# Feed-forward down-projection: the first sixteen of its 22 K-blocks recast as a seven-product Strassen–Winograd multiply, with new weight units, operand forms and PSUM bank plan

A Trainium2 kernel in Tile, reviewed for correctness before it was run.

## The reference

~~~python
import math
import jax, jax.numpy as jnp
from jax import lax
import numpy as np
D_MODEL = 1024
BATCH = 1
SEQ = 512
DEPTH = 1
CHUNK = 64
H_A = 8
D_A = 64
H_I = 4
D_I = 64
TOPK_MAX = 256
SPARSE_Q_BLOCK = 32
H_B = 4
D_B = 64
DENSE_Q_BLOCK = 128
D_FF = ((8 * D_MODEL + 3 * 256 - 1) // (3 * 256)) * 256
RMS_EPS = 1e-6
MASK_VALUE = -1e30
W_QA = H_A * D_A
W_KA = H_A * D_A
W_VA = H_A * D_A
W_QB = H_B * 2 * D_B
W_KB = H_B * 2 * D_B
W_VB = H_B * 2 * D_B
W_QI = H_I * D_I
W_KI = D_I
W_WI = H_I
W_G = 2 * D_MODEL
_WIDTHS = [W_QA, W_KA, W_VA, W_QB, W_KB, W_VB, W_QI, W_KI, W_WI, W_G]
SPLITS = [int(v) for v in np.cumsum(_WIDTHS)[:-1]]
W_IN = int(sum(_WIDTHS))
kernel_name = 'hybrid_dsa_diffattn_gated_block'
def rms_norm(x, g):
    xf = x.astype(jnp.float32)
    y = xf * lax.rsqrt(jnp.mean(xf * xf, axis=-1, keepdims=True) + RMS_EPS)
    return (y * g.astype(jnp.float32)).astype(x.dtype)
def alibi_slopes(n):
    return jnp.asarray(2.0 ** (-8.0 * np.arange(1, n + 1) / n), dtype=jnp.float32)
def dsa_sparse_attention(q, k, v, q_idx, k_idx, w_idx):
    B, S = q.shape[0], q.shape[1]
    n_sel = min(TOPK_MAX, S // 4)
    nblk = S // SPARSE_Q_BLOCK
    slopes = alibi_slopes(H_A)
    key_chunk = jnp.arange(S) // CHUNK
    kif = k_idx.astype(jnp.float32)
    def to_blocks(a):
        return a.reshape((B, nblk, SPARSE_Q_BLOCK) + a.shape[2:]).swapaxes(0, 1)
    def block(args):
        i, qb, qib, wb = args
        t = i * SPARSE_Q_BLOCK + jnp.arange(SPARSE_Q_BLOCK)
        t_chunk = t // CHUNK
        admissible = key_chunk[None, :] <= t_chunk[:, None]
        logits = jnp.einsum('bqhd,bsd->bqhs', qib.astype(jnp.float32), kif)
        idx_score = jnp.einsum('bqh,bqhs->bqs', wb.astype(jnp.float32), jax.nn.relu(logits))
        idx_score = jnp.where(admissible[None], idx_score, -jnp.inf)
        _, sel = lax.top_k(idx_score, n_sel)
        valid = (sel // CHUNK) <= t_chunk[None, :, None]
        k_sel = jax.vmap(lambda kk, ii: kk[ii])(k, sel)
        v_sel = jax.vmap(lambda vv, ii: vv[ii])(v, sel)
        s = jnp.einsum('bqhd,bqkhd->bhqk', qb.astype(jnp.float32),
                       k_sel.astype(jnp.float32)) * (D_A ** -0.5)
        dist = jnp.abs(t[None, :, None] - sel).astype(jnp.float32)
        s = s - slopes[None, :, None, None] * dist[:, None]
        s = jnp.where(valid[:, None], s, MASK_VALUE)
        p = jax.nn.softmax(s, axis=-1)
        o = jnp.einsum('bhqk,bqkhd->bqhd', p, v_sel.astype(jnp.float32))
        return o.astype(q.dtype)
    out = lax.map(block, (jnp.arange(nblk), to_blocks(q), to_blocks(q_idx), to_blocks(w_idx)))
    return out.swapaxes(0, 1).reshape(B, S, H_A * D_A)
def differential_attention(q, k, v, lam, subln_g, lambda_init):
    B, S = q.shape[0], q.shape[1]
    nblk = S // DENSE_Q_BLOCK
    slopes = alibi_slopes(H_B)
    key_pos = jnp.arange(S)
    key_chunk = key_pos // CHUNK
    kf = k.astype(jnp.float32)
    vf = v.astype(jnp.float32)
    def block(args):
        i, qb = args
        t = i * DENSE_Q_BLOCK + jnp.arange(DENSE_Q_BLOCK)
        s = jnp.einsum('bqhmd,bshmd->bhmqs', qb.astype(jnp.float32), kf) * (D_B ** -0.5)
        dist = jnp.abs(t[:, None] - key_pos[None, :]).astype(jnp.float32)
        bias = -slopes[:, None, None, None] * dist[None, None]
        allowed = key_chunk[None, :] <= (t // CHUNK)[:, None]
        s = jnp.where(allowed, s + bias, MASK_VALUE)
        p = jax.nn.softmax(s, axis=-1)
        a = p[:, :, 0] - lam * p[:, :, 1]
        o = jnp.einsum('bhqs,bshe->bqhe', a, vf)
        o = rms_norm(o, subln_g) * (1.0 - lambda_init)
        return o.astype(q.dtype)
    qblk = q.reshape((B, nblk, DENSE_Q_BLOCK) + q.shape[2:]).swapaxes(0, 1)
    out = lax.map(block, (jnp.arange(nblk), qblk))
    return out.swapaxes(0, 1).reshape(B, S, H_B * 2 * D_B)
def setup_inputs(seed: int = 0) -> dict:
    key = jax.random.key(seed)
    ks = jax.random.split(key, 24)
    f32 = jnp.float32
    def w(k, shape, fan_in, gain=1.0):
        return jax.random.normal(k, shape, f32) * (gain * fan_in ** -0.5)
    def g(k, n):
        return 1.0 + 0.02 * jax.random.normal(k, (DEPTH, n), f32)
    return {
        'x': jax.random.normal(ks[0], (BATCH, SEQ, D_MODEL), f32),
        'c': jax.random.normal(ks[1], (BATCH, D_MODEL), f32),
        'w_ada': w(ks[2], (DEPTH, D_MODEL, 6 * D_MODEL), D_MODEL, 0.5),
        'b_ada': 0.02 * jax.random.normal(ks[3], (DEPTH, 6 * D_MODEL), f32),
        'norm1_g': g(ks[4], D_MODEL),
        'w_in': w(ks[5], (DEPTH, D_MODEL, W_IN), D_MODEL),
        'qn_a': g(ks[6], D_A),
        'kn_a': g(ks[7], D_A),
        'qn_b': g(ks[8], D_B),
        'kn_b': g(ks[9], D_B),
        'lam_q1': 0.1 * jax.random.normal(ks[10], (DEPTH, D_B), f32),
        'lam_k1': 0.1 * jax.random.normal(ks[11], (DEPTH, D_B), f32),
        'lam_q2': 0.1 * jax.random.normal(ks[12], (DEPTH, D_B), f32),
        'lam_k2': 0.1 * jax.random.normal(ks[13], (DEPTH, D_B), f32),
        'subln_g': g(ks[14], 2 * D_B),
        'w_up_a': w(ks[15], (DEPTH, H_A * D_A, D_MODEL), H_A * D_A),
        'w_up_b': w(ks[16], (DEPTH, H_B * 2 * D_B, D_MODEL), H_B * 2 * D_B),
        'w_o': w(ks[17], (DEPTH, D_MODEL, D_MODEL), D_MODEL),
        'norm2_g': g(ks[18], D_MODEL),
        'w_ff1': w(ks[19], (DEPTH, D_MODEL, D_FF), D_MODEL),
        'w_ff3': w(ks[20], (DEPTH, D_MODEL, D_FF), D_MODEL),
        'w_ff2': w(ks[21], (DEPTH, D_FF, D_MODEL), D_FF),
    }
def reference(x, c, w_ada, b_ada, norm1_g, w_in, qn_a, kn_a, qn_b, kn_b,
              lam_q1, lam_k1, lam_q2, lam_k2, subln_g, w_up_a, w_up_b, w_o,
              norm2_g, w_ff1, w_ff3, w_ff2):
    B, S = x.shape[0], x.shape[1]
    cs = jax.nn.silu(c)
    for l in range(DEPTH):
        lambda_init = 0.8 - 0.6 * math.exp(-0.3 * l)
        mod = cs @ w_ada[l] + b_ada[l]
        shift1, scale1, gate1, shift2, scale2, gate2 = jnp.split(mod, 6, axis=-1)
        h = rms_norm(x, norm1_g[l]) * (1.0 + scale1[:, None]) + shift1[:, None]
        proj = h @ w_in[l]
        qa, ka, va, qb, kb, vb, qi, ki, wi, gates = jnp.split(proj, SPLITS, axis=-1)
        qa = rms_norm(qa.reshape(B, S, H_A, D_A), qn_a[l])
        ka = rms_norm(ka.reshape(B, S, H_A, D_A), kn_a[l])
        va = va.reshape(B, S, H_A, D_A)
        y_a = dsa_sparse_attention(qa, ka, va, qi.reshape(B, S, H_I, D_I), ki, wi)
        qb = rms_norm(qb.reshape(B, S, H_B, 2, D_B), qn_b[l])
        kb = rms_norm(kb.reshape(B, S, H_B, 2, D_B), kn_b[l])
        vb = vb.reshape(B, S, H_B, 2 * D_B)
        lam = (jnp.exp(jnp.sum(lam_q1[l].astype(jnp.float32) * lam_k1[l].astype(jnp.float32)))
               - jnp.exp(jnp.sum(lam_q2[l].astype(jnp.float32) * lam_k2[l].astype(jnp.float32)))
               + lambda_init)
        y_b = differential_attention(qb, kb, vb, lam, subln_g[l], lambda_init)
        g_a, g_b = jnp.split(jax.nn.sigmoid(gates), 2, axis=-1)
        merged = g_a * (y_a @ w_up_a[l]) + g_b * (y_b @ w_up_b[l])
        x = x + gate1[:, None] * (merged @ w_o[l])
        h2 = rms_norm(x, norm2_g[l]) * (1.0 + scale2[:, None]) + shift2[:, None]
        ff = (jax.nn.silu(h2 @ w_ff1[l]) * (h2 @ w_ff3[l])) @ w_ff2[l]
        x = x + gate2[:, None] * ff
    return x
_drawn_inputs = setup_inputs
def setup_inputs(seed=0):
    import zlib
    import numpy as np
    out = dict(_drawn_inputs(seed))
    spreads = {}
    factors = {'norm1_g': 4.969,
     'qn_a': 8.0,
     'kn_a': 8.0,
     'qn_b': 8.0,
     'kn_b': 8.0,
     'lam_q1': 200.0,
     'lam_k1': 2.677,
     'lam_q2': 47.8,
     'lam_k2': 8.863,
     'subln_g': 24.622,
     'norm2_g': 8.0}
    for name, (base, spread) in spreads.items():
        noise = np.random.default_rng([zlib.crc32(name.encode()), seed]).standard_normal(out[name].shape)
        drawn = base * np.exp(spread * noise) if base else spread * noise
        out[name] = __import__('jax').numpy.asarray(drawn.astype(out[name].dtype))
    for name, factor in factors.items():
        out[name] = (out[name] * factor).astype(out[name].dtype)
    return out
~~~

## The kernel before

This version passed the check below.

Parts that the change does not touch are left out, as marked.

~~~python
import heapq
from contextlib import ExitStack, contextmanager
import numpy as np
import concourse.bass as bass
import concourse.tile as tile
from concourse import bass_isa, mybir
from concourse._compat import with_exitstack
F32 = mybir.dt.float32
BF16 = mybir.dt.bfloat16
F32R = mybir.dt.float32r
AF = mybir.ActivationFunctionType
ALU = mybir.AluOpType
AX = mybir.AxisListType
P = 128
S = 512
D = 1024
DFF = 2816
NB = 4
EPS = 1e-6
LAMBDA_INIT = 0.2
MASKED = -3.0e38
TAKEN = -3.4e38
BIG = 1.0e30
A_SLOPE = [2.0 ** -(h + 1) for h in range(8)]
B_SLOPE = [2.0 ** -(2 * (h + 1)) for h in range(4)]
C_T, C_SC, N_CST = 0, 512, 520
V_BS, V_BH, V_G1, V_BS2, V_BH2, V_G2, V_QA, V_KA, V_QB, V_KB, V_SUB, V_CC, V_EYE = 0, 8, 16, 24, 32, 40, 48, 49, 50, 51, 52, 53, 61
N_VEC = 61 + P
QUADS = ["qb0", "kb0", "vb0", "qb1", "kb1", "vb1", "qa0", "ka0", "va0", "qa1", "ka1", "va1"]
QCOL = {"qa": 0, "ka": 512, "va": 1024, "qb": 1536, "kb": 2048, "vb": 2560}
PROG = """scores s8 g0 qb1 vb0 B1 vb1 B0 g3 qa0 g13 g12 kb1 ka0 s9 s8 s9 B2 va0 s99 s8 qa1 g10 B3 g8 ka1 A2 A0 A3 va1
A1 l2 A4 A6 l2 g2 g9 g5 A5 l2 A7 u0 g1 l2 u1 k1 g11 k1 g14 k1 g7 k1 g15 k1 u2 k1 u3 k1 g4 k1 g6 u4 u5 u6 u7 l99 k99"""
PROG = PROG.split()
def _units():
    u = [("p", k) for k in range(8)]
    for w in PROG:
        if w in QUADS:
            u += [(w, 0), (w, 1)]
        elif w[0] == "g":
            u.append(("g", int(w[1:])))
        elif w[0] == "u":
            u.append(("up", int(w[1:])))
    u += [("o", k, h) for h in range(2) for k in range(4)]
    for j in range(22):
        u += [("f1", j), ("f3", j)]
    u += [("f2", j) for j in range(22)]
    return u
UNITS = _units()
UIX = {u: i for i, u in enumerate(UNITS)}
def _consts():
    c = np.zeros((P, N_CST), np.float32)
    p = np.arange(P)[:, None]
    u = np.arange(S)[None, :]
    t = np.abs(p + 384 - u).astype(np.float32)
    t[0:64, 448:512] = BIG
    c[:, C_T:C_T + S] = t
    for j in range(4):
        c[0:64, C_SC + j] = -0.125 / A_SLOPE[2 * j]
        c[64:128, C_SC + j] = -0.125 / A_SLOPE[2 * j + 1]
        c[:, C_SC + 4 + j] = -0.125 / B_SLOPE[j]
    return c
def _pack(inp):
    f = {k: np.asarray(v) for k, v in inp.items()}
    w_in = f["w_in"][0]
    def stat(w):
        k = w.shape[0] // P
        return w.reshape(k, P, w.shape[1]).transpose(1, 0, 2).reshape(P, -1)
    wun = np.zeros((len(UNITS), P, 1024), np.float32)
    for i, u in enumerate(UNITS):
        if u[0] == "p":
            w = w_in[128 * u[1]:128 * u[1] + 128]
            w = np.concatenate([w[:, 3072:3396], w[:, 1536:1792], w[:, 2048:2304]], axis=1)
        elif u[0] in QUADS:
            c = QCOL[u[0][:2]] + 256 * int(u[0][2])
            w = stat(w_in[512 * u[1]:512 * u[1] + 512, c:c + 256])
        elif u[0] == "g":
            c = 3396 + 128 * u[1]
            w = stat(w_in[:, c:c + 128])
        elif u[0] == "up":
            c = slice(128 * u[1], 128 * u[1] + 128)
            w = np.concatenate([stat(f["w_up_a"][0][:, c]), stat(f["w_up_b"][0][:, c])], axis=1)
        elif u[0] == "o":
            w = stat(f["w_o"][0][256 * u[1]:256 * u[1] + 256, 512 * u[2]:512 * u[2] + 512])
        elif u[0] == "f1":
            w = stat(f["w_ff1"][0][:, 128 * u[1]:128 * u[1] + 128])
        elif u[0] == "f3":
            w = stat(f["w_ff3"][0][:, 128 * u[1]:128 * u[1] + 128])
        elif u[0] == "f2":
            w = f["w_ff2"][0][128 * u[1]:128 * u[1] + 128, :]
        wun[i, :, :w.shape[1]] = w
    wa = f["w_ada"][0]
    sec = [wa[:, 1024 * i:1024 * i + 1024] for i in range(6)]
    ba = f["b_ada"][0].reshape(6, 1024)
    def tcol(i):
        return sec[i].T.reshape(8, P, 1024)
    adat = np.stack([np.stack([tcol(1), tcol(0)], axis=1), np.stack([tcol(4), tcol(3)], axis=1)])
    adar = np.stack([sec[2].reshape(8, P, 1024), sec[5].reshape(8, P, 1024)])
    vec = np.zeros((P, N_VEC), np.float32)
    def col(v):
        return v.reshape(8, P).T
    vec[:, V_BS:V_BS + 8] = col(ba[1])
    vec[:, V_BH:V_BH + 8] = col(ba[0])
    vec[:, V_G1:V_G1 + 8] = col(f["norm1_g"][0])
    vec[:, V_BS2:V_BS2 + 8] = col(ba[4])
    vec[:, V_BH2:V_BH2 + 8] = col(ba[3])
    vec[:, V_G2:V_G2 + 8] = col(f["norm2_g"][0])
    for c, n in ((V_QA, "qn_a"), (V_KA, "kn_a"), (V_QB, "qn_b"), (V_KB, "kn_b")):
        vec[:, c] = np.tile(f[n][0], 2)
    vec[:, V_SUB] = f["subln_g"][0]
    vec[:, V_CC:V_CC + 8] = col(f["c"][0])
    vec[:, V_EYE:] = np.eye(P, dtype=np.float32)
    return {
        "x": np.ascontiguousarray(f["x"][0]),
        "c": np.ascontiguousarray(f["c"]),
        "adat": np.ascontiguousarray(adat),
        "adar": np.ascontiguousarray(adar),
        "brow": np.ascontiguousarray(np.stack([ba[2], ba[5]])),
        "vec": vec,
        "lam": np.stack([f[n][0] for n in ("lam_q1", "lam_k1", "lam_q2", "lam_k2")]).reshape(1, 256),
        "cst": _consts(),
        "wun": wun,
    }
W_MOVE, L_MOVE, S_MOVE = 250, -200, -100
ON_DVE = ('f1', 'f3', 'f2', 'p', 'o', 'up') + tuple(('g', j) for j in (14, 7, 15, 4, 6))
NRAW, NW, NT = 4, 3, 36
DMA_LAG = 2000.0
PE_SLACK = 300.0
FS = 2
DUP_POOL = ('kb0', 'kb1', 'ka0')
HA = 4, 4, 4, 1
XS = (0, 1, 2)
ADA_TAG = "pt"
PC, XE, IB, H_MOVE, GT = 4, 4, 8, 40, 1
LA = 2
NS, NSX, NPT = 4, 6, 4
AI = (0, 1, 2, 3)
BI = (0, 1, 2, 3)
# ... lines 138 to 161 left out
class Buf(Ref):
# ... lines 163 to 167 left out
    def real(self):
        if self.tile is None:
            self.tile = self.pool.tile(self.shape, F32, name=self.name, tag=self.tag)
# ... lines 171 to 177 left out
class Op:
    __slots__ = ("eng", "cost", "fn", "need", "then", "bufs", "new", "prio", "ready", "end", "lat", "start", "last", "seq", "table", "port")
class Order:
    HOP, FREE = 70.0, 200.0
    HOPS = {("PE", "PE"): 0, ("PE", "ACT"): 197, ("PE", "DVE"): 196, ("ACT", "ACT"): 153, ("ACT", "DVE"): 131, ("ACT", "PE"): 230,
            ("ACT", "POOL"): 159, ("DVE", "DVE"): 127, ("DVE", "ACT"): 128, ("DVE", "PE"): 256, ("DVE", "POOL"): 155,
            ("POOL", "DVE"): 60, ("POOL", "POOL"): 100, ("POOL", "PE"): 200, ("POOL", "ACT"): 100}
    BANKS = "mm", "sb", "tb"
    FIFO = ("raw", "whi", "wlo", "h", "m", "sx", "pt", "sb")
    def __init__(self):
        self.ops, self.shift = [], 0
    def op(self, eng, cost, fn, r=(), w=(), lat=0.0, also=(), after=(), table=None, port=False):
        o = Op()
        o.eng, o.cost, o.fn, o.lat = eng, cost, fn, lat
        o.prio = len(self.ops) + self.shift
        o.then, o.ready, o.end, o.last, o.seq = [], 0.0, None, None, len(self.ops)
        o.table, o.port = table, port
        deps, bufs = set(after), {}
        for x in r:
            deps.update(_hits(x.v.writes, x.key))
# ... lines 198 to 204 left out
        for x in r:
            for k in x.key if isinstance(x.key, frozenset) else (x.key,):
                x.v.reads.setdefault(k, []).append(o)
        for x in w:
            if x.key is None:
                x.v.writes, x.v.reads = {None: [o]}, {}
            else:
                for k in x.key if isinstance(x.key, frozenset) else (x.key,):
                    x.v.writes[k] = [o]
                    x.v.reads.pop(k, None)
        deps.discard(o)
        o.need = len(deps)
        for d in deps:
            d.then.append(o)
        for x in also:
            bufs[id(x)] = x
        o.bufs = list(bufs.values())
        for b in o.bufs:
            b.left += 1
        self.ops.append(o)
        return o
    @contextmanager
# ... lines 227 to 230 left out
    def plan(self, slots):
# ... lines 232 to 234 left out
        for o in self.ops:
            for b in o.bufs:
                if b.tag in line and id(b) not in seen:
                    seen.add(id(b))
                    line[b.tag].append((o.prio, id(b)))
        for t in line:
            line[t] = [i for _, i in sorted(line[t], key=lambda x: -x[0])]
# ... lines 242 to 250 left out
        while heap:
# ... lines 252 to 261 left out
            for e in engs:
# ... lines 263 to 305 left out
                n += 1
                heapq.heappush(heap, (pick.end + (self.HOP if e == "DMA" else self.FREE), n, "done", pick))
                n += 1
                for d in pick.then:
# ... lines 310 to 315 left out
                    if d.need == 0:
                        heapq.heappush(heap, (max(d.ready, now), n, "ready", d))
                        n += 1
        if len(out) != len(self.ops):
            stuck = [(e, x[3].prio, [b.name for b in x[3].bufs]) for e in engs for x in sorted(ready[e])[:4]]
            raise RuntimeError(f"no order at {now}: {stuck} {free}")
        return out, now
    def issue(self, slots):
        for o in self.plan(slots)[0]:
            o.fn()
@with_exitstack
def _body(ctx: ExitStack, tc: tile.TileContext, a, out):
    nc = tc.nc
    G = Order()
    pools, slots = {}, {}
    def pool(tag, shape, bufs, space=None):
        kw = {} if space is None else {"space": space}
        pools[tag] = (ctx.enter_context(tc.tile_pool(name="p" + tag, bufs=bufs, **kw)), shape)
        slots[tag] = bufs
    def new(tag, name):
        p, shape = pools[tag]
        return Buf(p, tag, shape, name)
    def pair(tag, name):
        if tag in ("m", "pt"):
            b = new(tag, name)
            return b[:, 0:512].k(0), b[:, 512:1024].k(1)
        return new(tag, name), new(tag, name)
    cpool = ctx.enter_context(tc.tile_pool(name="const", bufs=1))
    def const(n, name):
        return Buf(cpool, name, [P, n], name)
    pool("raw", [P, 1024], NRAW)
    pool("whi", [P, 1024], NW)
    pool("wlo", [P, 1024], NW)
    pool("h", [P, 8, 512], 2)
    pool("m", [P, 1024], 5)
    pool("t", [P, 512], NT)
    pool("s", [P, 512], NS)
    pool("sx", [P, 512], NSX)
    pool("pt", [P, 1024], NPT)
    pool("sm", [P, 16], 24)
    pool("mm", [P, 512], 4, bass.MemoryType.PSUM)
    pool("sb", [P, 512], 2, bass.MemoryType.PSUM)
    pool("tb", [P, 512], 2, bass.MemoryType.PSUM)
    exps = []
    def g(x):
        return x.get() if isinstance(x, Ref) else x
    def refs(*xs):
        return [x for x in xs if isinstance(x, Ref)]
    def act(o, i, n, f=AF.Copy, bias=None, scale=1.0, accum=None, also=(), after=()):
        def fn():
            if f == AF.Copy and bias is None and not isinstance(scale, Ref) and scale == 1.0:
                nc.scalar.copy(g(o), g(i))
            elif f == AF.Copy and bias is None:
                nc.scalar.mul(g(o), g(i), g(scale))
            else:
                kw = {}
# ... lines 372 to 376 left out
        table = f if f in (AF.Exp, AF.Sigmoid, AF.Silu) else None
        k, psum = len(refs(bias, scale, accum)), isinstance(i.v, Bank)
        op = G.op("ACT", (52 if psum else 94) + 0.833 * n + 93 * k, fn, refs(i, bias, scale), refs(o, accum), also=also,
                  after=exps if f == AF.Sigmoid else after, table=table)
        if f == AF.Exp:
            exps.append(op)
        return op
    def dve(n, fast, fn, r, w, k=0, two=()):
        G.op("DVE", 69 + (0.52 if fast else 1.04) * n + 61 * k, fn, refs(*r), refs(*w),
             port=bool(two) and not any(isinstance(x.v, Bank) for x in two))
    def sub(o, i, j, n):
        dve(n, False, lambda: nc.vector.tensor_sub(g(o), g(i), g(j)), (i, j), (o,), two=(i, j))
    def add(o, i, j, n):
        dve(n, False, lambda: nc.vector.tensor_add(g(o), g(i), g(j)), (i, j), (o,), two=(i, j))
    def mul(o, i, j, n):
        dve(n, False, lambda: nc.vector.tensor_mul(g(o), g(i), g(j)), (i, j), (o,), two=(i, j))
    def ts(o, i, s1, op0, n, s2=None, op1=None, fast=True):
        kw = {} if op1 is None else {"op1": op1}
        dve(n, fast, lambda: nc.vector.tensor_scalar(g(o), g(i), g(s1), g(s2), op0=op0, **kw), (i, s1, s2), (o,), len(refs(s1, s2)),
            (i,) if fast else ())
    def stt(o, i, s, j, op0, op1, n):
        dve(n, False, lambda: nc.vector.scalar_tensor_tensor(g(o), g(i), g(s), g(j), op0=op0, op1=op1), (i, s, j), (o,), len(refs(s)), (i, j))
    def padd(o, i, j, n):
        G.op("POOL", 147 + 2.106 * n, lambda: nc.gpsimd.tensor_add(g(o), g(i), g(j)), refs(i, j), refs(o), port=True)
    def ttr(o, i, j, scale, init, op0, op1, acc, n):
        dve(n, False, lambda: nc.vector.tensor_tensor_reduce(g(o), g(i), g(j), scale, init, op0, op1, g(acc)), (i, j), (o, acc), two=(i, j))
    def rsum(o, i, n):
        dve(n, False, lambda: nc.vector.tensor_reduce(g(o), g(i), axis=AX.X, op=ALU.add), (i,), (o,))
    def recip(o, i, n):
        dve(8 * n, False, lambda: nc.vector.reciprocal(g(o), g(i)), (i,), (o,))
# ... lines 407 to 409 left out
    def rstd(ssq, n, m):
        v, r = new("sm", "v")[:, 0:m], new("sm", "r")[:, 0:m]
        if n == 1:
            ts(v, ssq, EPS, ALU.add, m)
        else:
            ts(v, ssq, 1.0 / n, ALU.mult, m, EPS, ALU.add)
        rpow(r, v, m)
        return r
    def cp(o, i, n):
        return act(o.r(), i, n)
    def sb(o, i, hi, n):
        sub(o.r(), i, hi, n)
    def psub(o, i, hi, n):
        G.op("POOL", 147 + 2.106 * n, lambda: nc.gpsimd.tensor_sub(g(o.r()), g(i), g(hi)), (i, hi), (o,), port=True)
    def dma(o, src, kb, q="SP"):
        eng = {"SP": nc.sync, "ACT": nc.scalar, "POOL": nc.gpsimd}[q]
        G.op("DMA", max(300, kb * 2.55), lambda: eng.dma_start(g(o), src), (), (o,), lat=DMA_LAG)
    class Bank(Buf):
        def __init__(self, name, tag="mm"):
            super().__init__(pools[tag][0], tag, pools[tag][1], name)
            self.count = 0
        def mm(self, ap, lhsT, rhs, n):
            i = self.count
            self.count += 1
            G.op("PE", max(107, 13.4 + n / 2.4),
                 lambda: nc.tensor.matmul(g(ap), g(lhsT.r()), g(rhs.r()), start=i == 0, stop=i == self.count - 1), refs(lhsT, rhs), (ap,))
        def three(self, ap, wh, wl, mh, ml, n):
            self.mm(ap, wh, mh, n)
            self.mm(ap, wh, ml, n)
            self.mm(ap, wl, mh, n)
        def two(self, ap, q, qs, k, kl, ks, n):
            self.mm(ap, q[:, qs], k[:, ks], n)
            self.mm(ap, q[:, qs], kl[:, ks], n)
        def tr(self, ap, in_, idt):
            G.op("PE", 109, lambda: nc.tensor.transpose(g(ap), g(in_), g(idt)), refs(in_, idt), (ap,))
    cst = const(N_CST, "cst")
    vec = const(N_VEC, "vec")
    lamv = new("s", "lamv")[:, 0:256]
    ident, ones = vec[:, V_EYE:].k("eye"), const(P, "ones")
    toep = cst[:, C_T:C_T + S]
    mhalf = const(1, "mhalf")
    dve(1, True, lambda: nc.vector.memset(g(mhalf), -0.5), (), (mhalf,))
    raws, splits, nxt = {}, {}, [0]
    def load(u):
        if u[0] == "p":
            tq, ti = new("t", "praw"), new("t", "praw")
            dma(tq, a["wun"][UIX[u]][:, 324:836], 256)
            dma(ti[:, 0:324], a["wun"][UIX[u]][:, 0:324], 162)
            raws[u] = (ti[:, 0:324], tq)
            return
        t = new("raw", "raw")
        dma(t, a["wun"][UIX[u]], 512)
        raws[u] = (t, 1024)
    def split(u):
        if u not in raws:
            load(u)
        t, n = raws.pop(u)
        if u[0] == "f2" and u[1] >= 19:
            hi, lo = ([new("t", "f2") for _ in range(2)] for _ in range(2))
            for h in range(2):
                cp(hi[h], t[:, 512 * h:512 * h + 512], 512)
                sb(lo[h], t[:, 512 * h:512 * h + 512], hi[h], 512)
            splits[u] = hi, lo
            return
        hi = new("whi", "whi")
        if u[0] == "p":
            lo = new("wlo", "wlo")
            for x, c, m in ((n, slice(324, 836), 512), (t, slice(0, 324), 324)):
                cp(hi[:, c].k(m), x, m)
                (sb if "p" in ON_DVE else psub)(lo[:, c].k(m), x, hi[:, c].k(m), m)
            splits[u] = (hi, lo)
            return
        cp(hi[:, :n], t[:, :n], n)
        lo = new("wlo", "wlo")
        (sb if u[0] in ON_DVE or u in ON_DVE else psub)(lo[:, :n], t[:, :n], hi[:, :n], n)
        splits[u] = (hi, lo)
    def ahead(upto):
        upto = min(upto, len(UNITS))
        while nxt[0] < upto:
            u = UNITS[nxt[0]]
            with G.moved(-W_MOVE if nxt[0] > 16 else 0):
                (split_o if u[0] == "o" else split)(u)
            nxt[0] += 1
    def take(u):
        ahead(UIX[u] + 1 + (LA if u[0] != "p" or u[1] > 6 else 0))
        return splits.pop(u)
    crow = new("raw", "crow")
    dma(crow[0:1, :], a["c"], 4)
    xs = [new("m", "x") for _ in range(NB)]
    for t in range(XE):
        dma(xs[t], a["x"][t * P:(t + 1) * P, :], 512)
    csc = const(8, "csc")
    cs = new("m", "cs")
    dve(1, True, lambda: nc.vector.memset(g(ones), 1.0), (), (ones,))
    warm = new("sm", "warm")
    act(warm[0:1, 0:1], ones[0:1, 0:1], 1, AF.Silu)
    for h in range(2):
        b = Bank("cs", "tb")
        G.op("PE", 860, lambda b=b, h=h: nc.tensor.matmul(g(b), g(ones[0:1, :]), g(crow[0:1, 512 * h:512 * h + 512]), start=True, stop=True),
             (ones, crow), (b,))
        act(cs[:, 512 * h:512 * h + 512].k(h), b, 512, AF.Silu)
    dma(vec, a["vec"], 95)
    xr_ = {}
    for two in ((0, 1), (2, 3)):
        q, j = new("sm", "ssq"), [new("s", "junk").half() for _ in range(2)]
        act(j[0], xs[two[0]], 1024, AF.Square, scale=1.0 / 32, accum=q[:, 0:1].k(0))
        ttr(j[1], xs[two[1]], xs[two[1]], 1.0 / 1024, 0.0, ALU.mult, ALU.add, q[:, 1:2].k(1), 1024)
        r = rstd(q[:, 0:2], 1, 2)
        for i in range(2):
            xr_[two[i]] = r[:, i:i + 1]
    def scale_x(t):
        if t in XS:
            act(xs[t], xs[t], 1024, scale=xr_[t])
        else:
            ts(xs[t], xs[t], xr_[t], ALU.mult, 1024)
    for t in range(NB - 1):
        scale_x(t)
    mcol, acol, hcol = const(32, "mcol"), const(16, "acol"), const(16, "hcol")
    bs1 = const(16, "bs1")
    for s_, v0 in ((0, V_BS), (1, V_BS2)):
        ts(bs1[:, 8 * s_:8 * s_ + 8], vec[:, v0:v0 + 8], 1.0, ALU.add, 8)
    def one(c, j):
        return c[:, j:j + 1].k(j)
    def ada_col(s, cb):
        for i in range(2):
            w = new("raw" if s or i else ADA_TAG, "raw")
            dma(w, a["adat"][s][cb][i], 512)
            ttr(w, w, cs, 1.0, 0.0, ALU.mult, ALU.add, one(mcol, 16 * s + 2 * cb + i), 1024)
        k = 16 * s + 2 * cb
        bh, gn = ((V_BH, V_G1), (V_BH2, V_G2))[s]
        c = 8 * s + cb
        stt(one(acol, c), one(mcol, k), bs1[:, c:c + 1], vec[:, gn + cb:gn + cb + 1], ALU.add, ALU.mult, 1)
        add(one(hcol, c), one(mcol, k + 1), vec[:, bh + cb:bh + cb + 1], 1)
    hh, hl = new("h", "hh"), new("h", "hl")
    def hs_(x, k, n0=0, n1=512):
        if k == 0:
            w = 512 // PC
            return x[:, k, n0:n1].k(frozenset((0, p) for p in range(PC) if n0 < p * w + w and n1 > p * w))
        return x[:, k, n0:n1].k(k)
    def make_h(cb):
        b, f = Bank("xT", "tb"), new("t", "xT")
        pieces = PC if cb == 0 else 1
        n = 512 // pieces
        for p in range(pieces):
            for t in range(p * NB // pieces, (p + 1) * NB // pieces):
                b.tr(b[:, t * P:(t + 1) * P].k(p), xs[t][:, cb * P:(cb + 1) * P], ident)
            c = slice(p * n, p * n + n)
            act(f[:, c].k(p), b[:, c].k(p), n, AF.Identity, bias=one(hcol, cb), scale=one(acol, cb))
            h, l = (x[:, cb, c].k((0, p) if cb == 0 else cb) for x in (hh, hl))
            cast = cp(h, f[:, c].k(p), n)
            sb(l, f[:, c].k(p), h, n)
        return cast
    def stat_mm(bank, w, k, c=None, m=128, n0=0, n1=512, key=None):
        c = k * P if c is None else c
        ws = slice(c, c + m)
        bank.three(bank[:m, 0:n1 - n0], w[0][:, ws].k(key), w[1][:, ws].k(key), hs_(hh, k, n0, n1), hs_(hl, k, n0, n1), n1 - n0)
    def quad_mm(banks, w, k, t, w0=None, key=None):
        bank = banks[t // 2]
        c = (t % 2) * 256
        w0 = (k % 4) * 256 if w0 is None else w0
        ws = slice(w0, w0 + 256)
        n0 = t * P
        bank.three(bank[:, c:c + 256], hs_(hh, k, n0, n0 + P), hs_(hl, k, n0, n0 + P), w[0][:, ws].k(key), w[1][:, ws].k(key), 256)
    gk, gtmp, sub8 = const(8, "gk"), const(2, "gtmp"), const(1, "sub8")
    def make_gains():
        mul(gtmp[:, 0:1], vec[:, V_QA:V_QA + 1], vec[:, V_KA:V_KA + 1], 1)
        mul(gtmp[:, 1:2], vec[:, V_QB:V_QB + 1], vec[:, V_KB:V_KB + 1], 1)
        ts(gk[:, 0:4], cst[:, C_SC:C_SC + 4], gtmp[:, 0:1], ALU.mult, 4)
        ts(gk[:, 4:8], cst[:, C_SC + 4:C_SC + 8], gtmp[:, 1:2], ALU.mult, 4)
        ts(sub8, vec[:, V_SUB:V_SUB + 1], 1.0 - LAMBDA_INIT, ALU.mult, 1)
    store = {}
    HALF = slice(0, 64), slice(64, 128)
    def stack(out, b, n):
        for e in range(2):
            x = HALF[e]
            cp(out[e][x, :n].k(0), b[x, :n], n)
        for e in range(2):
            x, y = HALF[e], HALF[1 - e]
            sb(out[e][y, :n].k(1), b[x, :n], out[e][x, :n].k(0), n)
    def pcopy(o, i, n):
        G.op("POOL", 72 + 0.95 * n, lambda: nc.gpsimd.tensor_copy(g(o.r()), g(i.r())), refs(i), refs(o))
    def pzero(o, n, after):
        G.op("POOL", 72 + 0.82 * n, lambda: nc.gpsimd.memset(g(o), 0.0), (), (o,), after=after)
    def quad_out(name, banks):
        kind, br, n = name[0], name[1], int(name[2])
        if kind == "v":
            tl = []
            if br == "a":
                tl = [new("t", "va").rearrange("p (h x) -> p h x", h=4) for _ in range(NB)]
                src = [banks[t // 2][:, (t % 2) * 256:(t % 2) * 256 + 256].rearrange("p (h x) -> p h x", h=4) for t in range(NB)]
                for q in range(2):
                    for t in (2 * q, 2 * q + 1):
                        cp(tl[t][:, :, 0:64], src[t], 256)
                    for t in (2 * q, 2 * q + 1):
                        sb(tl[t][:, :, 64:128], src[t], tl[t][:, :, 0:64], 256)
            else:
                for q in range(2):
                    h, l = new("t", "vbh"), new("t", "vbl")
                    cp(h, banks[q], 512)
                    sb(l, banks[q], h, 512)
                    tl.append((h, l))
            store[name] = tl
            return
        ssq = new("sm", "qss")
        out = [[new("t", "qk") for _ in range(2 if kind == "q" else 4)] for _ in range(2)]
        for q in range(2):
            sq = new("s", "sq")
            squared = act(sq, banks[q], 512, AF.Square, also=out[0] + out[1])
            rsum(ssq[:, 8 * q:8 * q + 8].k(q), sq.rearrange("p (a b) -> p a b", b=64), 512)
        r = rstd(ssq, 64, 16)
# ... lines 620 to 837 left out
    def head_a(h):
# ... lines 839 to 863 left out
        if h % 2 == 1:
            yh, yl = new("t", "yah"), new("t", "yal")
            cp(yh, yf, 512)
            sb(yl, yf, yh, 512)
            yt["a", h // 2] = (yh, yl)
    def gate(j):
        w = take(("g", j))
        b = Bank("gate", "tb" if j == 0 and GT else "mm")
        for k in range(8):
            stat_mm(b, w, k)
        gate_out(j, b)
    merged = {}
    def up(m):
        wh, wl = take(("up", m))
        bs = []
        for i, br in enumerate("ab"):
            b = Bank("up")
            for k in range(4):
                yh, yl = yt[br, k]
                c = slice((4 * i + k) * P, (4 * i + k + 1) * P)
                b.three(b, wh[:, c], wl[:, c], yh, yl, 512)
            bs.append(b)
        for i in range(2):
            gt = gates[m + 8 * i]
            act(gt, gt, 512, AF.Sigmoid)
            mul(gt, bs[i], gt, 512)
        ga, gb = gates[m], gates[m + 8]
        add(ga, ga, gb, 512)
        h, l = new("t", "mh"), new("t", "ml")
        cp(h, ga, 512)
        sb(l, ga, h, 512)
        merged[m] = (h, l)
    accs = {}
    def ada_row(s, k):
        if k == 0:
            acc = new("m", "acc")
            accs[s] = acc
            G.op("POOL", 1200, lambda: nc.gpsimd.memset(g(acc), 0.0), (), (acc,))
            dma(acc[0:1, :], a["brow"][s:s + 1, :], 4)
        acc = accs[s]
        w = new("raw", "raw")
        dma(w, a["adar"][s][k], 512)
        stt(acc, w, csc[:, k:k + 1], acc, ALU.mult, ALU.add, 1024)
        if k == 7:
            gb = new("m", "gbc")
            h, l = new("whi", "acch"), new("wlo", "accl")
            cp(h, acc, 1024)
            sb(l, acc, h, 1024)
            for e in range(2):
                c = slice(512 * e, 512 * e + 512)
                b = Bank("acc", "tb")
                b.mm(b, ones, h[:, c], 512)
                b.mm(b, ones, l[:, c], 512)
                act(gb[:, c].k(e), b, 512)
            accs[s] = gb
    rounds = [(i, r) for i in range(1, NB) for r in range(17)]
    def select(n):
        for _ in range(n):
            if rounds:
                i, r = rounds.pop(0)
                with G.moved(S_MOVE):
                    if r < 16:
# ... lines 926 to 930 left out
    def ada_late(n):
        for _ in range(n):
            if late:
                k, s, j = late.pop(0)
                with G.moved(L_MOVE):
                    if k == "c":
# ... lines 937 to 939 left out
    def ada_cols(n):
        for _ in range(n):
            if late2:
                with G.moved(L_MOVE):
                    ada_col(1, late2.pop(0)[2])
    ohl = {}
    onum = [0]
    def split_o(u):
        load(u)
        t, _ = raws.pop(u)
        _, k, h = u
        if u in (("o", 0, 0), ("o", 1, 0)):
            raws[u] = (t, 1024)
            split(u)
            hi, lo = splits.pop(u)
            for kk in range(2):
                ohl[2 * k + kk, h] = (hi[:, kk * 512:kk * 512 + 512], lo[:, kk * 512:kk * 512 + 512])
            return
        for kk in range(2):
            i = onum[0]
            onum[0] += 1
            tag = "pt" if i < 4 else ("sx" if i < 7 else "t")
            hi, lo = pair(tag, "wo")
            cp(hi, t[:, kk * 512:kk * 512 + 512], 512)
            (sb if "o" in ON_DVE else psub)(lo, t[:, kk * 512:kk * 512 + 512], hi, 512)
            ohl[2 * k + kk, h] = (hi, lo)
    for w in PROG:
        if w in QUADS:
            quad(w)
        elif w == "scores":
            for i in range(1, NB):
                scores(i)
        else:
            {"s": select, "A": head_a, "B": head_b, "g": gate, "u": up, "l": ada_late, "k": ada_cols}[w[0]](int(w[1:]))
    ahead(UIX[("o", 3, 1)] + 1)
    h2h, h2l = new("h", "h2h"), new("h", "h2l")
    x2 = {}
    for t in range(NB):
        xr = new("m", "xr")
        dma(xr, a["x"][t * P:(t + 1) * P, :], 512)
        ss, s1 = new("sm", "x2s"), new("sm", "x2q")
        for h in range(2):
            b = Bank("wo", "mm")
            for k in range(8):
                mh, ml = merged[k]
                ts_ = slice(t * P, (t + 1) * P)
                oh, ol = ohl[k, h]
                b.three(b, mh[:, ts_], ml[:, ts_], oh, ol, 512)
            xn = new("t", "x2")
            hs = slice(512 * h, 512 * h + 512)
            mul(xn, b, accs[0][:, hs], 512)
            add(xn, xn, xr[:, hs].k(h), 512)
            x2[t, h] = xn
            act(xr[:, hs].k(h), xn, 512, AF.Square, accum=ss[:, h:h + 1].k(h))
        add(s1[:, 0:1], ss[:, 0:1], ss[:, 1:2], 1)
        r = rstd(s1[:, 0:1], 1024, 1)
        xm = new("m", "xm")
        def part(x, h):
            return x[:, 512 * h:512 * h + 512].k(frozenset((h, c) for c in range(4)))
        for h in range(2):
            ts(part(xm, h), x2[t, h], r, ALU.mult, 512)
        for h in range(2):
            b = Bank("h2T", "tb")
            for c in range(4):
                cb = 4 * h + c
                b.tr(b[:, c * P:(c + 1) * P], xm[:, cb * P:(cb + 1) * P].k((h, c)), ident)
            for c in range(4):
                cb = 4 * h + c
                o, i = xm[:, cb * P:(cb + 1) * P].k((h, c)), b[:, c * P:(c + 1) * P]
                if c < HA[t]:
                    act(o, i, P, AF.Identity, bias=one(hcol, 8 + cb), scale=one(acol, 8 + cb))
                else:
                    ts(o, i, one(acol, 8 + cb), ALU.mult, P, one(hcol, 8 + cb), ALU.add, fast=False)
            src = part(xm, h).rearrange("p (c x) -> p c x", c=4)
            dh = h2h[:, 4 * h:4 * h + 4, t * P:(t + 1) * P].k((t, h))
            dl = h2l[:, 4 * h:4 * h + 4, t * P:(t + 1) * P].k((t, h))
            cp(dh, src, 512)
            sb(dl, src, dh, 512)
    fs = {}
    ftags = ["t"] * ((NT - 8) // 2) + ["pt"] * NPT + ["sx"] * (NSX // 2) + ["m"] * 4
    late = last
    ffw, ffb = {}, {}
    def ff_mm(j, n0, n1):
        if j not in ffw:
            ffw[j] = take(("f1", j)), take(("f3", j))
            ffb[j] = Bank("ff1"), Bank("ff3")
        for b, w in zip(ffb[j], ffw[j]):
            for k in range(8):
                ks = slice(k * P, (k + 1) * P)
                hk = [x[:, k, n0:n1] for x in (h2h, h2l)]
                if n1 < 512:
                    hk = [x.k(frozenset((t, k // 4) for t in range(n1 // P))) for x in hk]
                b.three(b[:, n0:n1], w[0][:, ks], w[1][:, ks], hk[0], hk[1], n1 - n0)
    for j in range(FS):
        ff_mm(j, 0, 256)
    for j in range(22):
        if j >= 6:
            ada_late(1)
        ff_mm(j, 256 if j < FS else 0, 512)
        b1, b3 = ffb[j]
        s = new("s", "silu")
        act(s, b1, 512, AF.Silu)
        mul(s, b3, s, 512)
        h, l = pair(ftags[j], "f")
        cp(h, s, 512)
        sb(l, s, h, 512)
        fs[j] = (h, l)
    ob = {(t, h): Bank("ff2", ("mm", "mm", "sb", "tb")[t]) for t in range(NB) for h in range(2)}
    NK = 16
    for j in range(NK):
        w = take(("f2", j))
        for t in range(NB):
            for h in range(2):
                hs = slice(512 * h, 512 * h + 512)
                ts_ = slice(t * P, (t + 1) * P)
                ob[t, h].three(ob[t, h], fs[j][0][:, ts_], fs[j][1][:, ts_], w[0][:, hs], w[1][:, hs], 512)
    ws = {}
    for j in range(NK, 22):
        ws[j] = [x if isinstance(x, list) else (x[:, 0:512], x[:, 512:1024]) for x in take(("f2", j))]
    for t in range(NB):
        for h in range(2):
            ts_ = slice(t * P, (t + 1) * P)
            b = ob[t, h]
            halves = ((0, 256), (256, 512)) if (t, h) == (NB - 1, 1) else ((0, 512),)
            for n0, n1 in halves:
                n, c = n1 - n0, slice(n0, n1)
                gs, rest = accs[1][:, 512 * h + n0:512 * h + n1], x2[t, h][:, c]
                if n0:
                    first = new("s", "first")[:, 0:n]
                    mul(first, b[:, c], gs, n)
                    add(first, first, rest, n)
                    b, c, rest = Bank("ff2"), slice(0, n), first
                for j in range(NK, 22):
                    b.three(b[:, c], fs[j][0][:, ts_], fs[j][1][:, ts_], *(x[h][:, n0:n1] for x in ws[j]), n)
                o = new("s", "out")[:, 0:n]
                mul(o, b[:, c], gs, n)
                add(o, o, rest, n)
                q = nc.sync if h == 0 or n0 else nc.scalar
                G.op("DMA", max(460, 1.44 * n),
                     lambda o=o, q=q, t=t, d0=512 * h + n0, n=n: q.dma_start(out[t * P:(t + 1) * P, d0:d0 + n], g(o)), (o,), (), lat=2000.0)
    with tc.manual_schedule():
        G.issue(slots)
def kernel(**inputs):
    import concourse.bacc as _bacc
    from concourse.bass_utils import run_bass_kernel_spmd as _run
    nc = _bacc.Bacc("TRN2", target_bir_lowering=False, num_devices=1)
    arrays = {f"in_{k}": v for k, v in _pack(inputs).items()}
    a = {k[3:]: nc.dram_tensor(k, v.shape, mybir.dt.from_np(v.dtype), kind="ExternalInput").ap() for k, v in arrays.items()}
    out = nc.dram_tensor("out_y", (S, D), F32, kind="ExternalOutput").ap()
    with tile.TileContext(nc) as tc:
        _body(tc, a, out)
    r = _run(nc, [arrays], core_ids=[0])
    return r.results[0]["out_y"].reshape(1, S, D)
~~~

## The change

The change cuts TensorE work in the last matrix product by pairing the first sixteen K-blocks of `w_ff2` into eight even/odd pairs and computing each 2x2 block product with seven multiplications instead of eight. Weight combinations are formed on load in `split` (`fe`, `fo`, `go`, `gt`), and activation combinations in `form`. Four products accumulate in eight PSUM banks, are drained into SBUF sums, and three more products follow. The combined sums are gated and folded into the residual `x2`, after which blocks 16 to 21 and the output code run as before.

~~~diff
--- before.py
+++ after.py
@@ -30,8 +30,9 @@
 QCOL = {"qa": 0, "ka": 512, "va": 1024, "qb": 1536, "kb": 2048, "vb": 2560}
 PROG = """scores s8 g0 qb1 vb0 B1 vb1 B0 g3 qa0 g13 g12 kb1 ka0 s9 s8 s9 B2 va0 s99 s8 qa1 g10 B3 g8 ka1 A2 A0 A3 va1
 A1 l2 A4 A6 l2 g2 g9 g5 A5 l2 A7 u0 g1 l2 u1 k1 g11 k1 g14 k1 g7 k1 g15 k1 u2 k1 u3 k1 g4 k1 g6 u4 u5 u6 u7 l99 k99"""
 PROG = PROG.split()
+NP, FD = 8, 1
 def _units():
     u = [("p", k) for k in range(8)]
     for w in PROG:
         if w in QUADS:
@@ -42,9 +43,13 @@
             u.append(("up", int(w[1:])))
     u += [("o", k, h) for h in range(2) for k in range(4)]
     for j in range(22):
         u += [("f1", j), ("f3", j)]
-    u += [("f2", j) for j in range(22)]
+    for k in range(NP):
+        u += [("fe", k), ("fo", k)]
+    for k in range(NP):
+        u += [("go", k), ("gt", k)]
+    u += [("f2", j) for j in range(2 * NP, 22)]
     return u
 UNITS = _units()
 UIX = {u: i for i, u in enumerate(UNITS)}
 def _consts():
@@ -84,8 +89,13 @@
         elif u[0] == "f1":
             w = stat(f["w_ff1"][0][:, 128 * u[1]:128 * u[1] + 128])
         elif u[0] == "f3":
             w = stat(f["w_ff3"][0][:, 128 * u[1]:128 * u[1] + 128])
+        elif u[0] in ("fe", "fo", "go"):
+            j = 2 * u[1] + (u[0] != "fe")
+            w = f["w_ff2"][0][128 * j:128 * j + 128, :]
+        elif u[0] == "gt":
+            w = f["w_ff2"][0][256 * u[1]:256 * u[1] + 128, 512:]
         elif u[0] == "f2":
             w = f["w_ff2"][0][128 * u[1]:128 * u[1] + 128, :]
         wun[i, :, :w.shape[1]] = w
     wa = f["w_ada"][0]
@@ -457,13 +467,39 @@
             dma(ti[:, 0:324], a["wun"][UIX[u]][:, 0:324], 162)
             raws[u] = (ti[:, 0:324], tq)
             return
         t = new("raw", "raw")
-        dma(t, a["wun"][UIX[u]], 512)
+        if u[0] == "gt":
+            dma(t[:, 0:512], a["wun"][UIX[u]][:, 0:512], 256)
+        else:
+            dma(t, a["wun"][UIX[u]], 512)
         raws[u] = (t, 1024)
     def split(u):
         if u not in raws:
             load(u)
+        if u[0] in ("fe", "go"):
+            return
+        if u[0] == "fo":
+            e, o = raws.pop(("fe", u[1]))[0], raws.pop(u)[0]
+            (e0, e1), (o0, o1) = ([x[:, 512 * h:512 * h + 512].k(h) for h in range(2)] for x in (e, o))
+            sub(e1, e1, e0, 512)
+            sub(o1, o1, e1, 512)
+            sub(o0, o0, o1, 512)
+            for v, x in ((("fe", u[1]), e), (u, o)):
+                hi, lo = new("whi", "whi"), new("wlo", "wlo")
+                cp(hi, x, 1024)
+                sb(lo, x, hi, 1024)
+                splits[v] = (hi, lo)
+            return
+        if u[0] == "gt":
+            o, t = raws.pop(("go", u[1]))[0], raws.pop(u)[0][:, 0:512]
+            sub(t, o[:, 512:1024], t, 512)
+            for v, x, n in ((("go", u[1]), o, 1024), (u, t, 512)):
+                hi, lo = new("whi", "whi")[:, :n], new("wlo", "wlo")[:, :n]
+                cp(hi, x, n)
+                sb(lo, x, hi, n)
+                splits[v] = (hi, lo)
+            return
         t, n = raws.pop(u)
         if u[0] == "f2" and u[1] >= 19:
             hi, lo = ([new("t", "f2") for _ in range(2)] for _ in range(2))
             for h in range(2):
@@ -1015,9 +1051,30 @@
             dl = h2l[:, 4 * h:4 * h + 4, t * P:(t + 1) * P].k((t, h))
             cp(dh, src, 512)
             sb(dl, src, dh, 512)
     fs = {}
-    ftags = ["t"] * ((NT - 8) // 2) + ["pt"] * NPT + ["sx"] * (NSX // 2) + ["m"] * 4
+    fz = [new("t", "fz") for _ in range(NP)]
+    fy = [new("t", "fy") for _ in range(NP)]
+    fn = [new("t", "fn") for _ in range(NP)]
+    fm = [new("t", "fm") for _ in range((NP + 1) // 2)]
+    early = [("pt", "m"), ("m", "m"), ("t", "t")]
+    ftags = ["sx"] * (NSX // 2) + ["pt"] * (NPT - 1)
+    fa = {}
+    def form(k):
+        f11, f22 = (fz[k][:, 256 * h:256 * h + 256].k(h) for h in range(2))
+        f12, f21 = (fy[k][:, 256 * h:256 * h + 256].k(h) for h in range(2))
+        s1, s2 = (fn[k][:, 256 * h:256 * h + 256].k(h) for h in range(2))
+        c = 256 * (k % 2)
+        add(s1, f21, f22, 256)
+        sub(s2, s1, f11, 256)
+        sub(f21, f11, f21, 256)
+        sub(fm[k // 2][:, c:c + 256].k(k % 2), f12, s2, 256)
+    def parts(x, h, l, after=()):
+        act(h.r(), x, 512, after=after)
+        sb(l, x, h, 512)
+        return h, l
+    def split_first(k, his, los):
+        fa[k] = [parts(x, h, l) for x, h, l in zip((fz[k], fn[k]), his, los)]
     late = last
     ffw, ffb = {}, {}
     def ff_mm(j, n0, n1):
         if j not in ffw:
@@ -1038,22 +1095,73 @@
         ff_mm(j, 256 if j < FS else 0, 512)
         b1, b3 = ffb[j]
         s = new("s", "silu")
         act(s, b1, 512, AF.Silu)
-        mul(s, b3, s, 512)
-        h, l = pair(ftags[j], "f")
-        cp(h, s, 512)
-        sb(l, s, h, 512)
-        fs[j] = (h, l)
-    ob = {(t, h): Bank("ff2", ("mm", "mm", "sb", "tb")[t]) for t in range(NB) for h in range(2)}
-    NK = 16
-    for j in range(NK):
-        w = take(("f2", j))
-        for t in range(NB):
-            for h in range(2):
-                hs = slice(512 * h, 512 * h + 512)
-                ts_ = slice(t * P, (t + 1) * P)
-                ob[t, h].three(ob[t, h], fs[j][0][:, ts_], fs[j][1][:, ts_], w[0][:, hs], w[1][:, hs], 512)
+        k = j // 2
+        if k >= NP:
+            mul(s, b3, s, 512)
+            h, l = pair(ftags[j - 2 * NP], "f")
+            cp(h, s, 512)
+            sb(l, s, h, 512)
+            fs[j] = (h, l)
+            continue
+        for h in range(2):
+            z = (fz if h == j % 2 else fy)[k]
+            c = slice(256 * h, 256 * h + 256)
+            mul(z[:, c].k(h), b3[:, c], s[:, c], 256)
+        if j % 2:
+            form(k)
+            if k < len(early):
+                split_first(k, *(pair(x, "fh") for x in early[k]))
+    more = [x[:, i, :].k(i) for x in (new("h", "fh"), new("h", "fh")) for i in range(8)]
+    pa, pc = [Bank("ff2a") for _ in range(2)], [Bank("ff2c") for _ in range(2)]
+    pb, pd = [Bank("ff2b", "sb") for _ in range(2)], [Bank("ff2d", "tb") for _ in range(2)]
+    def prods(banks, hl_, c0, w, n0):
+        hi, lo = hl_
+        for i, b in enumerate(banks):
+            c = slice(c0 + i * P, c0 + i * P + P)
+            b.three(b, hi[:, c], lo[:, c], w[0][:, n0:n0 + 512], w[1][:, n0:n0 + 512], 512)
+    for k in range(NP):
+        we, wo_ = take(("fe", k)), take(("fo", k))
+        if len(early) <= k + FD < NP:
+            split_first(k + FD, (more.pop(0), more.pop(0)), (new("t", "fl"), new("t", "fl")))
+        z, n = fa[k]
+        todo = [(pa, z, 0, we, 0), (pc, n, 0, we, 512), (pb, n, 256, wo_, 512), (pd, z, 256, wo_, 0)]
+        if k == NP - 1:
+            todo[1:3] = todo[2:0:-1]
+        for x in todo:
+            prods(*x)
+    ue, uv, uw = [], [], []
+    for i in range(2):
+        e, v, w = new("t", "ue"), new("t", "uv"), new("t", "uw")
+        done = act(e, pa[i], 512)
+        add(v, pb[i], e, 512)
+        add(w, pc[i], v, 512)
+        add(v, pd[i], v, 512)
+        ue.append(e)
+        uv.append(v)
+        uw.append(w)
+    pg, pe, pf = [Bank("ff2g") for _ in range(2)], [Bank("ff2e") for _ in range(2)], [Bank("ff2f", "sb") for _ in range(2)]
+    for k in range(NP):
+        y = parts(fy[k], more.pop(0) if more else new("t", "fh"), new("t", "fl"), (done,))
+        if k % 2 == 0:
+            m = parts(fm[k // 2], new("t", "fh"), new("t", "fl"), (done,))
+        wo_, wt = take(("go", k)), take(("gt", k))
+        prods(pg, y, 0, wo_, 0)
+        prods(pe, m, 256 * (k % 2), wo_, 512)
+        prods(pf, y, 256, wt, 0)
+    ob = {}
+    def rest_of(u, t, h):
+        mul(u, u, accs[1][:, 512 * h:512 * h + 512], 512)
+        add(x2[t, h], u, x2[t, h], 512)
+    for i in range(2):
+        x = new("t", "ux")
+        add(x, pf[i], uw[i], 512)
+        add(uv[i], pf[i], uv[i], 512)
+        ob[i, 0], ob[i, 1], ob[2 + i, 0], ob[2 + i, 1] = pg[i], pe[i], Bank("ff2", "tb"), Bank("ff2", "sb")
+        for u, t, h in ((ue[i], i, 0), (uw[i], i, 1), (uv[i], 2 + i, 0), (x, 2 + i, 1)):
+            rest_of(u, t, h)
+    NK = 2 * NP
     ws = {}
     for j in range(NK, 22):
         ws[j] = [x if isinstance(x, list) else (x[:, 0:512], x[:, 512:1024]) for x in take(("f2", j))]
     for t in range(NB):
~~~

## The check

The check is the build for the chip, then a run in the instruction-level simulator with its race detector on. The run must end, and the outputs must be finite and agree with the reference within bounds. The ways it can end:

A. it passes
B. a data race: two accesses to the same memory (SBUF, PSUM or DRAM) that nothing orders, a PSUM bank conflict among them
C. a semaphore race: a wait that different increments can meet, or an increment or clear that is not ordered with a wait and can change what the wait sees
D. deadlock or hang: instructions wait on each other for ever, whether the build finds the cycle, the simulator stops, or the run times out
E. NaN or inf turns up in an output or on the way
F. wrong values: finite, but they differ from the reference by more than the check allows
G. a read of memory that was never written or still holds another tile's data, or an access out of bounds
H. the build refuses the kernel: no space, an operand or instruction that the hardware rules do not allow, or a check of the builder such as low-precision accumulation
I. the chip stops the program with an error

## The review, before the run

**Algebra.** The loop over `h` leaves `fz` = [A11 | A22] and `fy` = [A12 | A21]. `form` gives S1 = A21+A22, S2 = S1−A11, S3 = A11−A21 (in place) and S4 = A12−S2. `fo` leaves e = [B11 | T1] and o = [−T4 | T2], and `gt` gives T3 = B22−B12.

The banks are then pa = P1, pc = P5, pb = P6, pd = −P4, pg = P2, pe = P3 and pf = P7. The sums are `uv` = P1+P6−P4, `uw` = P1+P6+P5 and `x` = `uw`+P7, with `uv` gaining P7. All four output quadrants come out right, signs included. `uw` is read for `x` before `rest_of` scales it.

**Packing.** `gt` takes rows `256*k` and columns 512 on, which is B12. `fo` and `go` take block 2k+1. Only columns 0:512 of the `gt` raw tile are loaded and read.

**Unit order.** `take(("fe",k))` runs ahead through `fo` k, so both entries of `splits` exist. The same holds for `go` and `gt`.

**"t" slots (36).** At the end of the ff loop the live tiles are 8 x2, 8 fy, 4 fm, 5 fz, 5 fn and 4 early splits, which is 34. In stage one, each later split takes one slot and then frees one. In the second stage the count is about 32, before the `f2` 19–21 splits, which the raw FIFO holds back. This is tight, but no cycle was found.

**Other SBUF pools.** "m" needs acc, gbc and three early buffers, exactly 5. "pt" needs 1+3 and "sx" needs 6. `more` gives 16 slices: 10 go to stage one and 6 to stage two, and the last two come from "t".

**PSUM slots.** Stage one uses 4 mm, 2 sb and 2 tb banks. `after=(done,)` keeps pg and pe from claiming mm before pa drains. pf takes sb after pb. The new `Bank("ff2", "sb")` tiles follow pf's last read.

**Operands and order.** Every new matmul operand is written through `.r()`. Each DVE instruction has at most one PSUM input. Tile draws the semaphores from tile accesses.

**Hand-over to the unchanged tail.** This deserves the least trust. pg and pe carry on accumulating blocks 16–21, so `ob[0..1, *]` hold full 512-column sums. `ob[2+i,0], ob[2+i,1]` are instead fresh banks, `Bank("ff2", "tb"), Bank("ff2", "sb")`, because their Winograd part is already in `x2`. Nothing has been multiplied into them when the tail starts.

The tail treats (t, h) = (3, 1) specially: `halves = ((0, 256), (256, 512))`.
- Trip n0 = 0 issues 6 × 3 = 18 matmuls into `b[:, 0:256]` of `ob[3,1]`.
- Trip n0 = 256 first runs `mul(first, b[:, c], gs, n)` with `c` still `slice(256, 512)`. Only afterwards does it switch to a new `Bank("ff2")`.

In the old code that read was sound: sixteen K-blocks had been accumulated over all 512 columns of `ob[3,1]`. Now no instruction writes columns 256:512 of this tile. They are 256 fp32 × 4 B = 1 KiB per partition, in an sb slot whose last full writer was a `pf` bank. The PSUM page of the Trainium skill says `first_mm` clears written-bits over the bank but leaves the data, so the starting matmul on columns 0:256 does not initialise the rest.

The planner cannot see this. The read has key None and simply depends on the matmuls into the other half. The tile has a slot from its first matmul, so the build has no reason to stop either. The simulator should refuse the read, because those bytes still belong to an earlier tile. Without that guard, stale P7 times the gate would be added to output rows 384–511, columns 768–1023, which is a plain value error.

**Numerics.** Three-product splitting is kept, and Winograd's extra cancellation is a few fp32 roundings. No new overflow path appears.

Chances: A 4%, B 1%, C 1%, D 4%, E 3%, F 5%, G 79%, H 2%, I 1%.

Forecast: G

## The result

The version read memory that it had not written, or went out of bounds.

~~~text
RuntimeError: Attempt to read data for psum tensor ff2_7543 (id: 301) accessed memory that's potentially conflicting with
  - ff2f_7082 (line 180, id: 297)
~~~

## The repair

A later version passed the same check. Against the failing version:

~~~diff
--- before.py
+++ after.py
@@ -1167,22 +1167,19 @@
     for t in range(NB):
         for h in range(2):
             ts_ = slice(t * P, (t + 1) * P)
             b = ob[t, h]
             halves = ((0, 256), (256, 512)) if (t, h) == (NB - 1, 1) else ((0, 512),)
             for n0, n1 in halves:
                 n, c = n1 - n0, slice(n0, n1)
                 gs, rest = accs[1][:, 512 * h + n0:512 * h + n1], x2[t, h][:, c]
                 if n0:
-                    first = new("s", "first")[:, 0:n]
-                    mul(first, b[:, c], gs, n)
-                    add(first, first, rest, n)
-                    b, c, rest = Bank("ff2"), slice(0, n), first
+                    b, c = Bank("ff2"), slice(0, n)
                 for j in range(NK, 22):
                     b.three(b[:, c], fs[j][0][:, ts_], fs[j][1][:, ts_], *(x[h][:, n0:n1] for x in ws[j]), n)
                 o = new("s", "out")[:, 0:n]
                 mul(o, b[:, c], gs, n)
                 add(o, o, rest, n)
                 q = nc.sync if h == 0 or n0 else nc.scalar
                 G.op("DMA", max(460, 1.44 * n),
                      lambda o=o, q=q, t=t, d0=512 * h + n0, n=n: q.dma_start(out[t * P:(t + 1) * P, d0:d0 + n], g(o)), (o,), (), lat=2000.0)
     with tc.manual_schedule():
~~~

## Why

The fault lies where the new PSUM plan meets the unchanged output loop. In the failing version, `ob[2 + i, 0], ob[2 + i, 1]` are bound to `Bank("ff2", "tb"), Bank("ff2", "sb")`. These banks start empty, because the sixteen transformed K-blocks for rows `2 + i` have already been gated and added to `x2` by `rest_of`. Only `ob[0..1, *]` (`pg[i], pe[i]`) arrive holding sums over all 512 columns.

The output loop was written for banks that already hold sixteen K-blocks. At (t, h) = (3, 1) it uses `halves = ((0, 256), (256, 512))`.

1. At n0 = 0, c is columns 0 to 255. Blocks 16 to 21 issue 6 × 3 = 18 matmuls, all into `b[:, c]` of `ob[3, 1]`. They are the first writes to that tile, and they cover half of it.
2. At n0 = 256, c is columns 256 to 511, and `mul(first, b[:, c], gs, n)` reads them before `b` is replaced by a new `Bank("ff2")`. No instruction has written those columns of this tile.

The pool for "sb" has two slots. Their previous tiles were the two `Bank("ff2f", "sb")`, which wrote all 512 columns. The two new `ff2` banks take those slots. The unwritten columns therefore still belong to an `ff2f` tile, which is what the message reports: `ff2_7543` against `ff2f_7082`.

The tags single out the tile. Among the banks named `ff2`, only `ob[2, 1]` and `ob[3, 1]` sit in "sb", where `ff2f` lived. `ob[2, 1]` takes the undivided half `(0, 512)`, so it is written in full before it is read. That leaves `ob[3, 1]`.

Before the change the same `mul` was sound. Its loop over `NK = 16` blocks had accumulated into all 512 columns of every `ob` bank.

The repair deletes `first`, the `mul` and the `add`, and no longer rebinds `rest`. Deleting the `mul` removes the bad read. The other deletions follow from it, since `first` has no source left.

This is a cure. `rest` keeps the value `x2[t, h][:, c]`, taken while c was still columns 256 to 511. `rest_of(u, t, h)`, run for `(x, 2 + i, 1)`, has already put the gated sixteen-block part there. The second half therefore becomes blocks 16 to 21 times the gate, plus `x2`, which is the whole sum.

Clearing the bank first would also have given zeros to read (not run), but for a term that is already counted in `x2`.

Every changed line of the repair belongs to this fault. The rest of the rewrite stands as it was and passed the check with it: the pairing algebra, the weight units, the slot counts and the other banks.

The message does not say which of `pf[0]` and `pf[1]` is `ff2f_7082`, nor how far off the values would have been.

## On a chip

It would do harm: the `mul` would read the old `ff2f` sums, and gated stale data would be added to rows 384 to 511, columns 768 to 1023 of the output, with no error raised by this read. This rests on the code and on the Trainium skill's page "PSUM — Partial Sum Buffer", which says that a matmul starting a group clears written-bits over the bank but leaves the bytes it does not write readable with their old data. No chip run is shown.

## The review in hindsight

The review found the fault, its place and its letter. The deciding step was to carry the new meaning of `ob` into the loop that the diff leaves alone: "Nothing has been multiplied into them when the tail starts." It then walked the two halves of (3, 1) with the current value of `c`, and saw that the read comes before `b` is replaced.

It also predicted the previous owner of the bytes, "an sb slot whose last full writer was a `pf` bank", and the tool names an `ff2f` tile. Its slot counts for "t", which it called tight, and for "m" and PSUM raised no alarm, and the repaired version passes with the same counts. No real flaw shows.

## What to carry to other kernels

When a change alters what a buffer holds on entry to code that the diff leaves alone, reread that code with the new contents, its special-case trips above all. For each PSUM read, list the columns that this tile's own matmuls have written; a group's starting matmul clears bits over the bank, in the quadrants it writes, but does not initialise columns outside its output. When a partial sum moves from PSUM into an SBUF residual, look again at every later line that still fetches it from PSUM: such a line may count the term twice or read bytes that this tile never wrote.
